# A change to a kernel

A Trainium2 kernel in raw Bass. Each change is traced through the code before it is run; then its result is given, and at the end why.

## The inputs

From the reference program:

~~~python
D_MODEL = 2048
BATCH = 1
SEQ = 256
DEPTH = 2
HEAD_DIM = 128
D_MIX = D_MODEL
N_HEADS_A = 10
N_HEADS_B = 6
N_HEADS_C = 8
N_HEADS_D = 8
IDX_HEADS = 16
IDX_DIM = 64
TOPK_MAX = 256
DILATED = ((128, 1), (512, 4), (2048, 16))
BLOCK = 128
ROPE_THETA = 10000.0
EPS = 1e-6
A_Q = N_HEADS_A * HEAD_DIM
IDX_Q = IDX_HEADS * IDX_DIM
B_W = N_HEADS_B * HEAD_DIM
C_W = N_HEADS_C * HEAD_DIM
D_W = N_HEADS_D * HEAD_DIM
SPLIT0 = (A_Q, HEAD_DIM, HEAD_DIM, IDX_Q, IDX_DIM, IDX_HEADS, B_W, B_W, B_W, D_MIX)
SPLIT1 = (C_W, C_W, C_W, D_W, D_W, D_W, N_HEADS_D, D_MIX)
IN0 = sum(SPLIT0)
IN1 = sum(SPLIT1)
F32 = jnp.float32
DEPTH_2 = 1
MIX_WIDTH = D_MODEL
NSA_HEADS = 8
NSA_KV_HEADS = 2
HEAD_DIM_2 = MIX_WIDTH // 2 // NSA_HEADS
NSA_WIDTH = NSA_HEADS * HEAD_DIM_2
GQA_GROUP = NSA_HEADS // NSA_KV_HEADS
KV_WIDTH = NSA_KV_HEADS * HEAD_DIM_2
ROPE_DIM = HEAD_DIM_2 // 4
ROPE_THETA_2 = 500000.0
CMP_LEN = 32
CMP_STRIDE = 16
CMP_HIDDEN = 2 * HEAD_DIM_2
SEL_LEN = 64
N_GATES = 3
def setup_inputs(seed=0):
    out = dict(first_inputs(seed))
    for name, value in second_inputs(seed + 1).items():
        if name != "x":
            out[name + "_2"] = value
    return out
def setup_inputs(seed=0):
    import zlib
    import numpy as np
    out = dict(_drawn_inputs(seed))
    spreads = {}
    factors = {'norm0': 3.512,
     'norm1': 4.839,
     'ff1_pre_g_2': 4.094,
     'ff1_post_g_2': 5.879,
     'mix_pre_g_2': 3.349,
     'mix_post_g_2': 13.265,
     'cmp_pos_k_2': 6.599,
     'nsa_gate_b_2': 46.309,
     'rg_b_a_2': 54.633,
     'rg_b_i_2': 40.988,
     'attn_out_g_2': 26.37,
     'rec_out_g_2': 26.669,
     'ff2_pre_g_2': 22.841,
     'ff2_post_g_2': 36.728,
     'ple_pre_g_2': 34.367,
     'ple_post_g_2': 25.248,
     'cmp_pos_v_2': 5.906,
     'conv_b_2': 4.946}
    for name, (base, spread) in spreads.items():
        noise = np.random.default_rng([zlib.crc32(name.encode()), seed]).standard_normal(out[name].shape)
        drawn = base * np.exp(spread * noise) if base else spread * noise
        out[name] = __import__('jax').numpy.asarray(drawn.astype(out[name].dtype))
    for name, factor in factors.items():
        out[name] = (out[name] * factor).astype(out[name].dtype)
    return out
~~~

## The kernel

This version passes the check below. Parts that the changes do not touch are left out, as marked.

~~~python
from contextlib import ExitStack
import numpy as np
import concourse.bass as bass
from concourse import mybir
F32 = mybir.dt.float32
F32R = mybir.dt.float32r
I32 = mybir.dt.int32
ACT = mybir.ActivationFunctionType
ALU = mybir.AluOpType
AX_X = mybir.AxisListType.X
P = 128
SEQ = 256
# ... lines 13 to 15 left out
BW = 512
UC = 4
UNIT = UC * BW
RAW = 4
PARTS = 2
DFF = 5632
FB = DFF // BW
HD = 128
# ... lines 24 to 45 left out
        both = np.stack([np.cos(ang), np.sin(ang)], 1).astype(np.float32)
# ... lines 47 to 65 left out
def build(nc, t):
    blocks, units_of, block_of = [], {}, {}
    def plan(w, c0, widths, chunks=KC):
        first = len(blocks)
# ... lines 70 to 72 left out
        return first
    def plan_other(units):
        return in_turn([(None, 0, 0, [None] * units)])
    def in_turn(several, turns=None):
        first = len(blocks)
        blocks.extend((None,) + b for b in several)
        if turns is None:
            turns = [n for n, b in enumerate(several) for _ in b[3]]
        for n in turns:
            b = first + n
            units_of.setdefault(b, []).append(len(block_of))
            block_of[len(block_of)] = (b, len(units_of[b]) - 1)
        for b in range(first, len(blocks)):
            blocks[b] = (units_of[b][0],) + blocks[b][1:]
        return first
    def out_blocks(w):
        k = [(c, UC) for c in range(0, KC, UC)]
        first = in_turn([(w, 0, BW, k), (w, BW, BW, k)], [0, 1] * 4)
        plan(w, 2 * BW, [BW] * 2)
        return first
# ... lines 93 to 123 left out
    PLE_GATE = plan(t["w_ple_gate_2"], 0, [BW] * 4)
    PROJ_LAST = plan(t["w_ple_proj_2"], 3 * BW, [BW], 2)
    KEPT = {PROJ_AT_FF: 0, PROJ_AT_FF + 1: 1, PROJ_AT_MIX: 2}
    N_UNITS = len(block_of)
# ... lines 128 to 135 stand in the diff
    pair_of, drains_before, drains = {}, {}, [0, 0]
    for b in range(len(blocks)):
        if b not in (FF1, FF2):
            beside_compressions = MIX_TOGETHER < b < MIX_Q and b not in CMP
# ... lines 140 to 142 left out
    turned_before, gained_before, n_turned, n_gained = {}, {}, 0, 0
    for name, steps, normed in (("n0", 8, True), ("y0", 8, False), ("n1", 8, True), ("y1", 8, False),
                                ("ff1", 8, True), ("h1", 2 * FB, False), ("mix", 8, True), ("attn", 4, True), ("p", 2, False),
                                ("ff2", 8, True), ("h2", 2 * FB, False), ("ple", 8, True)):
        turned_before[name], gained_before[name] = n_turned, n_gained
        n_turned += steps
        n_gained += steps if normed else 0
    with ExitStack() as ctx:
# ... lines 151 to 155 left out
        with nc.sbuf_tensor("w_lo", [P, RAW, UNIT], F32R) as w_lo:
            pass
        raw = sb("raw", [P, RAW, UNIT])
        w_hi = sb("w_hi", [P, RAW, UNIT], F32R)
# ... lines 160 to 172 left out
        with ExitStack() as parts_space:
# ... lines 174 to 177 left out
            xs_third = parts_space.enter_context(nc.sbuf_tensor("xs_third", [P, 1, 4, P], F32R))
            parts_space.enter_context(nc.sbuf_tensor("up_to_fourth", [P, 1024], F32))
            xs_fourth = parts_space.enter_context(nc.sbuf_tensor("xs_fourth", [P, 1, 4, P], F32R))
            parts_space.enter_context(nc.sbuf_tensor("up_to_first", [P, 3072], F32))
            xs_first = parts_space.enter_context(nc.sbuf_tensor("xs_first", [P, 2, 4, P], F32R))
        z = sb("z", [P, 2 * W1 + 48])
        with nc.sbuf_tensor("work", [P, 4096], F32) as work:
            pass
        with nc.sbuf_tensor("value_parts", [P, 32, 2, 32], F32R) as value_parts:
            pass
        with nc.sbuf_tensor("xs_lo", [P, 4, 4, P], F32R) as xs_lo:
            pass
        with nc.sbuf_tensor("xs", [P, 4, 4, P], F32) as xs:
# ... lines 191 to 193 left out
        with nc.sbuf_tensor("key_parts", [P, 32, 2, 32], F32R) as key_parts:
# ... lines 195 to 197 left out
        with nc.sbuf_tensor("forget_rest", [P, NT, SEQ], F32) as forget_rest:
# ... lines 199 to 206 left out
        ps = ctx.enter_context(nc.psum_tensor("ps", [P, 8, BW], F32))
# ... lines 208 to 228 left out
        GAIN = {"n0": 0, "n1": 16, "ff1": 32, "mix": 48, "attn": 64, "rec": 72, "ff2": 80, "ple": 96}
# ... lines 230 to 237 left out
        xs_runs = [(0, 2, xs_first), (2, 3, xs_third), (3, 4, xs_fourth)][0:max(1, NS - 1)]
# ... lines 239 to 241 left out
        x_pairs = lambda x, c, tt: x[:].rearrange("p (q c) n -> p q c n", c=UC)[:, SUMMED[0]:SUMMED[-1] + 1:SUMMED[1] - SUMMED[0], c, tt * P:(tt + 1) * P]
# ... lines 243 to 292 left out
        raw_landed = [sem(f"raw_landed_{j}") for j in range(RAW)]
# ... lines 294 to 296 left out
        parts_used = sem("parts_used")
        drained = [sem("even_drained"), sem("odd_drained")]
        st_scaled, st_turned, st_gained, st_hi, st_done = (
# ... lines 300 to 319 left out
        ff_tanh, ff_silu, hid_ready, added = (sem(n) for n in ("ff_tanh", "ff_silu", "hid_ready", "added"))
        xs_made, xs_hi_ready, xs_ready = sem("x_sums_made"), sem("x_sums_hi"), sem("x_sums_ready")
# ... lines 322 to 324 left out
        shared_done, p1_copied, rest_summed, rest_done, gates_summed, ups_summed = (
# ... lines 326 to 373 left out
            if b >= PLE_GATE:
                return ple_gate[:, :, c0:c0 + width]
            return res[:, :, c0:c0 + width]
# ... lines 377 to 383 stand in the diff
            pairs = count // 2
            if pairs >= 3:
                with eng.Fori(0, pairs) as i:
                    for r in range(2):
                        body(i * 2 + r, i, r)
            else:
                for n in range(2 * pairs):
                    body(n, n // 2, n % 2)
            for n in range(2 * pairs, count):
# ... lines 393 to 401 left out
        def landed_part(tile, u, j):
            b, place = block_of[u] if isinstance(u, int) else (FF1, 0)
            chunk = blocks[b][4][place]
            if chunk is None:
# ... lines 406 to 439 left out
        def keys_kept(n):
            return n >= 2 and jobs[n][0] is jobs[n - 2][0] and jobs[n][2] == jobs[n - 2][2]
# ... lines 442 to 469 left out
        def _(sp):
            def load(u, j, dst, src, first=False):
                if not first:
                    sp.wait_ge(parts_used, u - (RAW - 1))
                sp.dma_start(dst, src).then_inc(raw_landed[j], 16)
            def slot(j, chunks, width):
                return raw[:, j, :].rearrange("p (k n) -> p k n", k=UC)[:, 0:chunks, 0:width]
            def load_block(b):
                u, w, c0, width, units = blocks[b]
                for g, (k0, n) in enumerate(units):
# ... lines 480 to 491 left out
                    j = (u + g) % RAW
                    load(u + g, j, slot(j, n, width),
                         w[k0 * P:(k0 + n) * P, c0:c0 + width].rearrange("(k p) n -> p k n", p=P), u < RAW)
            def load_units(u0, u1):
                for u in range(u0, u1):
                    b, place = block_of[u]
                    _, w, c0, width, units = blocks[b]
                    j = u % RAW
                    if b in CMP:
                        w1 = t[("cmp_k_w1", "cmp_v_w1")[CMP.index(b)]]
# ... lines 502 to 507 left out
            def load_run(b, count):
                u, w, c0, width, units = blocks[b]
                def body(n, i, r):
                    for j, (k0, m) in enumerate(units):
# ... lines 512 to 514 left out
            def load_ff(b, gate, up, down, then):
                u0 = first_unit[b]
                def gate_up(u, i):
                    for m, w in enumerate((gate, up)):
# ... lines 519 to 521 left out
                def gate_and_up(u, i):
                    for j in range(4):
                        for m, w in enumerate((gate, up)):
                            slot_no = (2 * j + m) % RAW
# ... lines 526 to 531 left out
                gate_up(u0, 0)
                then()
                with sp.Fori(0, FB - 1) as i:
                    gate_and_up(i * 12 + (u0 + 8), i + 1)
                    down4(i * 12 + (u0 + 16), i)
                down4(u0 + 12 * FB - 4, FB - 1)
# ... lines 538 to 561 left out
            sp.wait_ge(parts_used, end_unit[CMP[0]])
# ... lines 563 to 614 left out
        def _(pe):
            at = [0]
            def unit(u, j, k0, n, width, bank, first, last, x=(x_hi, x_lo), half=None, low=None, mid=None):
                hi = w_hi[:, j, :].rearrange("p (k n) -> p k n", k=UC)
                lo = w_lo[:, j, :].rearrange("p (k n) -> p k n", k=UC)
                by_part = isinstance(u, int) and u < 2
                for c in range(n) if half is None else range(half * n // 2, (half + 1) * n // 2):
                    if mid and c == 1:
                        mid()
                    if by_part and c < n - 1:
                        pe.wait_ge(first_lo_ready, u * (UC - 1) + c + 1)
                    elif isinstance(u, int) and u in HALVED:
                        if c == 0:
                            pe.wait_ge(half_parts_ready, HALVED.index(u) + 1)
                        elif c == n // 2:
                            pe.wait_ge(parts_ready, u + 1)
                    elif by_part or c == 0:
                        pe.wait_ge(parts_ready, u + 1)
                    for tt in range(NT):
                        o = ps[:, bank + tt, 0:width]
                        s = slice(tt * P, (tt + 1) * P)
                        nc.tensor.matmul(o, x[0][:, k0 + c, s], hi[:, c, 0:width], start=first and c == 0, stop=False)
                        nc.tensor.matmul(o, x[0][:, k0 + c, s], lo[:, c, 0:width], start=False, stop=False)
                        if low is None:
                            m = nc.tensor.matmul(o, x[1][:, k0 + c, s], hi[:, c, 0:width], start=False,
                                                 stop=last and c == n - 1)
                if low is not None:
                    low()
                    for c in range(n):
                        for tt in range(NT):
                            m = nc.tensor.matmul(ps[:, bank + tt, 0:width], x[1][:, k0 + c, tt * P:(tt + 1) * P],
                                                 hi[:, c, 0:width], start=False, stop=last and c == n - 1)
                if half != 0:
                    m.then_inc(parts_used, 1)
            def unit_by_tile(u, j, k0, n, width, bank, first, last, x=(x_hi, x_lo), before=None, mid=None, low=None,
# ... lines 650 to 670 left out
                m.then_inc(parts_used, 1)
# ... lines 672 to 707 left out
            def turn(name, s, chunks, r=None, gain=False):
# ... lines 709 to 712 left out
                elif not isinstance(k, int) or k >= 2:
                    pe.wait_ge(st_done, k - 1)
# ... lines 715 to 721 left out
            def staged(name, g, next_unit):
                pe.wait_ge(st_hi, turned_before[name] + 2 * g + 2)
                next_unit(g, lambda: pe.wait_ge(st_done, turned_before[name] + 2 * g + 2))
# ... lines 725 to 733 left out
            def tiled_first_block(name, src, ready, next_unit, others=()):
# ... lines 735 to 747 left out
                for g in range(4):
                    def before(tt):
                        if tt and g < 3:
                            turn_tile(2 * g + 2)
                        pe.wait_ge(st_hi, turned_before[name] + 2 * g + tt + 1)
                    def low(tt):
                        pe.wait_ge(st_done, turned_before[name] + 2 * g + tt + 1)
# ... lines 755 to 835 left out
            def turn_y(layer, g):
                zz, c0 = ((z0, G0), (z1, G1))[layer]
                last = 16 * layer + 16
# ... lines 839 to 842 left out
                elif g == 1:
                    pe.wait_ge(qk_copied, last)
                    pe.wait_ge(negated, last)
                elif g == 2:
                    pe.wait_ge(probs_copied, last)
                    pe.wait_ge(out_written, last)
                else:
                    pe.wait_ge(st_done, turned_before[f"y{layer}"] + 4)
# ... lines 851 to 856 left out
            def next_y(layer):
                place = block_of[at[0]][1]
                s = turned_before[f"y{layer}"] + 2 * (place + 1)
                pe.wait_ge(st_hi if place else st_done, s)
                advance(1, low=lambda: pe.wait_ge(st_done, s))
# ... lines 862 to 908 left out
            def heads(n0, n1):
                for n in range(n0, n1):
# ... lines 911 to 928 left out
                    if n > n0:
# ... lines 930 to 956 left out
            first_block("n0", of_res, lambda s: pe.wait_ge(x_landed[s // 2] if s else x_first_tile_landed, 16),
# ... lines 958 to 976 left out
            for g in range(4):
                pe.wait_ge(idx_copied, g + 1)
                for tt, keys in enumerate((P, SEQ)):
# ... lines 980 to 1015 left out
            def first_gate_unit(b):
                def unit_of(g, low, before=None, mid=None):
# ... lines 1018 to 1020 left out
                    if before:
# ... lines 1022 to 1029 left out
                        unit_by_tile(u, u % RAW, g * UC, UC, BW, 2, g == 0, g == 3, before=before, mid=mid,
                                     low=low)
                    else:
                        unit(u, u % RAW, g * UC, UC, BW, 2, g == 0, g == 3, low=low)
                return unit_of
            def feed_forward(b, no, hname):
                u0 = first_unit[b]
                h0 = no * FB
                a0 = added_before(no)
                def product(u, bank):
                    for j in range(4):
                        unit(u + j, j, j * UC, UC, BW, bank, j == 0, j == 3)
# ... lines 1042 to 1047 left out
                                                    ident[:])
                        m.then_inc(st_turned, 1)
                def three(bank, held, moving, start=False, stop=False):
                    x, w = held, moving
# ... lines 1052 to 1058 stand in the diff
                    xsum = lambda m: [xs_hi[q][:, m], xs_lo[:, q, m]]
                    of = lambda w, c: [t[:, c] for t in w]
                    sums = lambda m: [t[:, m] for t in (ws_hi, ws_lo)]
                    def plain(bank, w):
                        for c in (2, 3):
                            for tt in range(NT):
# ... lines 1065 to 1071 stand in the diff
                        between()
# ... lines 1073 to 1078 stand in the diff
                    pe.wait_ge(ws_ready, n * 2 + 2)
                    three(3, x(1, 1), sums(2), False, p == 3).then_inc(ws_used, 1)
                    if before_rest:
                        before_rest()
                    pe.wait_ge(parts_ready, u + 1)
                    three(6, x(0, 0), of(gate, 0), first, last)
                    three(2, x(1, 0), of(gate, 1), False, p == 3).then_inc(parts_used, 1)
                    pe.wait_ge(parts_ready, u + 2)
                    m = three(7, xsum(2), of(up, 0), first, last)
                    if last:
                        m.then_inc(shared_done, 1)
                    m = three(0, xsum(3), of(up, 1))
                    if p == 3:
                        pe.wait_ge(plain_ready, n * 2 + 2)
                        m = plain(0, up)
                    m.then_inc(parts_used, 1)
# ... lines 1095 to 1102 stand in the diff
                        if last and j == 3:
                            last()
                        unit(u + j, j, 0, UC, BW, down_bank(i, j), True, True, (h_hi, h_lo))
                def turn_last():
# ... lines 1107 to 1112 left out
                def down_last(u):
                    pe.wait_ge(st_done, turned_before[hname] + 2 * FB)
                    for j in range(4):
                        pe.wait_ge(added, 4 * (FB - 1) + a0 + j - 1)
                        if j < 3:
                            unit(u + j, j, 0, UC, BW, 4 + 2 * (j % 2), True, True)
                        else:
                            unit_by_tile(u + j, j, 0, UC, BW, 4 + 2 * (j % 2), True, True, signal=True)
                def between_halves(i):
                    turn_hidden(i)
# ... lines 1123 to 1145 stand in the diff
            last_and_first_block("ff1", of_res, lambda s: pe.wait_ge(res_gained, s // 2 + 1), first_gate_unit(FF1))
            feed_forward(FF1, 0, "h1")
            def updated(no):
                return lambda s: pe.wait_ge(res_updated, 8 * no + s + 1)
            tiled_first_block("mix", of_res, updated(0), next_by_tile)
            def until(u):
                while at[0] < u:
# ... lines 1153 to 1156 left out
                    m = CMP.index(b)
                    j = at[0] % RAW
# ... lines 1159 to 1161 left out
                    if at[0] in HALVED:
                        pe.wait_ge(half_parts_ready, HALVED.index(at[0]) + 1)
# ... lines 1164 to 1173 left out
                    i.then_inc(parts_used, 1)
# ... lines 1175 to 1187 left out
            pe.wait_ge(st_done, turned_before["mix"] + 8)
            pe.wait_ge(rotated, 4)
            for m, c0 in enumerate((ZKC, ZVC)):
# ... lines 1191 to 1250 left out
            pe.wait_ge(st_done, turned_before["attn"] + 2)
            advance(1)
            pe.wait_ge(st_done, turned_before["attn"] + 4)
# ... lines 1254 to 1259 left out
            pe.wait_ge(st_done, turned_before["p"] + 2)
# ... lines 1261 to 1264 left out
            def product_of_tile(u, x, tt):
                b, place = block_of[u]
                _, _, _, width, units = blocks[b]
                j = u % RAW
# ... lines 1269 to 1272 left out
                for c in range(n):
                    first, last = place + c == 0, place == len(units) - 1 and c == n - 1
                    nc.tensor.matmul(o, x[0][:, k0 + c, s], hi[:, c, 0:width], start=first, stop=False)
                    nc.tensor.matmul(o, x[0][:, k0 + c, s], lo[:, c, 0:width], start=False, stop=False)
                    m = nc.tensor.matmul(o, x[1][:, k0 + c, s], hi[:, c, 0:width], start=False, stop=last)
# ... lines 1278 to 1284 left out
            product_of_tile(gate, (x_hi, x_lo), 1).then_inc(parts_used, 1)
            product_of_tile(proj, (p_hi, p_lo), 1).then_inc(parts_used, 1)
        @block.scalar
        def _(act):
# ... lines 1289 to 1316 left out
            def splits(u, j0, n):
                for k in range(n):
                    split_hi(u + k, (j0 + k) % RAW)
# ... lines 1320 to 1322 left out
            def drain(b):
# ... lines 1324 to 1331 left out
                act.wait_ge(parts_used, end_unit[b])
# ... lines 1333 to 1413 left out
            def run(b, count, zz, c0):
                u = first_unit[b]
                def body(n, i, r):
                    splits(n * 4 + (u + 2), 2, 4)
                    pair = pair_of[b + r]
                    act.wait_ge(parts_used, n * 4 + (u + 4))
# ... lines 1420 to 1449 left out
            def hi_group(name, g, gain=True):
                for s in (2 * g, 2 * g + 1):
                    dst = x_hi[:, g * UC:(g + 1) * UC, (s % 2) * P:(s % 2 + 1) * P]
                    if gain:
                        act.wait_ge(st_gained, gained_before[name] + s + 1)
                        nc.scalar.activation(dst, gained[:, s % 2], ACT.Copy).then_inc(st_hi, 1)
                    else:
                        act.wait_ge(st_turned, turned_before[name] + s + 1)
# ... lines 1458 to 1517 left out
            def copy_qk(n):
# ... lines 1519 to 1524 left out
                turned = slice(0, SEQ if keys_kept(n) else 2 * SEQ)
                nc.scalar.activation(qkT[:, n % 2, turned], ps[:, 7, turned], ACT.Copy).then_inc(qk_copied, 1)
# ... lines 1527 to 1575 left out
            def heads(n0, n1):
                held, rest, flush = lagging(advance)
                for n in range(n0, n1):
# ... lines 1579 to 1612 left out
            def mixer_heads():
# ... lines 1614 to 1616 left out
                for n in range(32, 48):
# ... lines 1618 to 1620 left out
                    if n == 36:
                        act.wait_ge(made["rec_ready"], 1)
                        act.wait_ge(parts_used, first_unit[MIX_Q2] + 2)
# ... lines 1624 to 1639 left out
            def y_hi(layer, g):
                for tt in range(NT):
                    s = 2 * g + tt
                    act.wait_ge(st_turned, turned_before[f"y{layer}"] + s + 1)
# ... lines 1644 to 1650 left out
            first_block("n0", norm=res_norm(x_there))
# ... lines 1652 to 1706 left out
            def feed_forward(b, no, hname):
                u0 = first_unit[b]
                h0 = no * FB
                def hidden_hi(i, dst=h_hi, bank=6):
                    for s in range(2):
                        act.wait_ge(st_turned, i * 2 + (turned_before[hname] + s + 1))
                        nc.scalar.activation(dst[:, 0:UC, s * P:(s + 1) * P],
                                             ps[:, bank + s, :].rearrange("p (k n) -> p k n", k=UC),
                                             ACT.Copy).then_inc(st_hi, 1)
                def gate_tanhs(u, i):
                    act.wait_ge(parts_used, u + 4)
                    if not isinstance(i, int) or i or h0:
# ... lines 1719 to 1722 left out
                def pair_hi(u, j, n):
                    for m in range(2):
                        act.wait_ge(raw_landed[j + m], u * 4 + (16 - 4 * j))
                        nc.scalar.activation(w_hi[:, j + m, UNIT // 2:], raw[:, j + m, UNIT // 2:],
                                             ACT.Copy).then_inc(plain_hi_ready, 1)
                    nc.scalar.activation(w_hi[:, j, 0:UNIT // 2], raw[:, j, 0:UNIT // 2], ACT.Copy).then_inc(hi_ready, 1)
                    act.wait_ge(ws_made, n * 4 + 2)
                    nc.scalar.activation(ws_hi[:, 0:2], ws[:, 0:2], ACT.Copy).then_inc(ws_hi_ready, 1)
                    act.wait_ge(ws_made, n * 4 + 4)
# ... lines 1732 to 1765 stand in the diff
                u = at[0] - 16
                splits(u + 10, 2, 3)
                hidden_hi(FB - 1, x_hi, 2)
                split_next(u + 13)
                split_next(at[0] - 2)
                for j in range(3):
                    if j < 2:
                        split_next(at[0] - 1 + j)
                    act.wait_ge(added, added_before(no) + 4 * (FB - 1) + j + 1)
                    tail_sums([out2[:, tt, j * BW:(j + 1) * BW] for tt in range(NT)], j, 2.0)
                for tt in range(NT):
                    act.wait_ge(tail_added, 2 * no + tt + 1)
# ... lines 1778 to 1780 left out
            def updated_norm(no):
                return res_norm(lambda g: act.wait_ge(res_updated, 8 * no + 2 * g + 2))
# ... lines 1783 to 1871 left out
            for s in range(2):
                act.wait_ge(st_turned, turned_before["p"] + s + 1)
# ... lines 1874 to 1880 left out
            act.wait_ge(parts_used, end_unit[MIX_OUT + 3])
# ... lines 1882 to 1890 left out
            for tt in range(NT):
                if tt == 0:
                    act.wait_ge(made["last_gate_tile"], 1)
                else:
                    nc.scalar.preload_act_table(ACT.Tanh)
                    act.wait_ge(parts_used, end_unit[b])
# ... lines 1897 to 1902 left out
        def _(dve):
# ... lines 1904 to 1912 left out
            def split_lo(u, j):
                if isinstance(u, int) and u in HALVED:
                    dve.wait_ge(half_hi_ready, HALVED.index(u) + 1)
# ... lines 1916 to 1932 left out
            def splits(u, j0, n):
                for k in range(n):
                    split_lo(u + k, (j0 + k) % RAW)
            def drain(b):
                kind = drain_kind[b]
                done = lambda: dve.wait_ge(parts_used, end_unit[b])
# ... lines 1939 to 1994 left out
            def reciprocal_root(dst=None):
                norms[0] += 1
                dve.wait_ge(root_ready, norms[0])
                if dst is not None:
                    V.reciprocal(dst, root).then_inc(rstd_ready, 1)
# ... lines 2000 to 2004 left out
            def lo_group(name, g, gain=True, between=None):
                banks = [ps[:, 6 + tt, :].rearrange("p (k n) -> p k n", k=UC) for tt in range(NT)]
                if gain:
                    for tt in range(NT):
                        dve.wait_ge(st_turned, turned_before[name] + 2 * g + tt + 1)
                        if g:
                            dve.wait_ge(st_done, turned_before[name] + 2 * g - 1 + tt)
# ... lines 2012 to 2016 left out
                for tt in range(NT):
                    dve.wait_ge(st_hi, turned_before[name] + 2 * g + tt + 1)
                    c = (slice(None), slice(g * UC, (g + 1) * UC), slice(tt * P, (tt + 1) * P))
                    V.tensor_tensor(x_lo[c], gained[:, tt] if gain else banks[tt], x_hi[c].bitcast(F32),
                                    ALU.subtract).then_inc(st_done, 1)
# ... lines 2022 to 2037 left out
            def gain_tile(name, g, tt):
                s = 2 * g + tt
                dve.wait_ge(st_turned, turned_before[name] + s + 1)
                if g:
                    dve.wait_ge(st_done, turned_before[name] + s - 1)
# ... lines 2043 to 2045 left out
            def lo_tile(name, g, tt):
                dve.wait_ge(st_hi, turned_before[name] + 2 * g + tt + 1)
                c = (slice(None), slice(g * UC, (g + 1) * UC), slice(tt * P, (tt + 1) * P))
                V.tensor_tensor(x_lo[c], gained[:, tt], x_hi[c].bitcast(F32), ALU.subtract).then_inc(st_done, 1)
            def tiled_first_block(name, update, norm, last, work_behind):
                first, second, third, fourth, fifth, sixth = work_behind
# ... lines 2052 to 2100 left out
            def rotate(zz, tt, c0, n, step, half, cos, sin, last=None):
# ... lines 2102 to 2112 left out
                else:
                    i.then_inc(last, 1)
# ... lines 2115 to 2152 left out
            def write_out(n):
# ... lines 2154 to 2164 left out
                for tt in range(NT):
                    if kind in ("selected", "window"):
                        dst = o_attn[:, tt, h * HD:(h + 1) * HD]
# ... lines 2168 to 2357 left out
            def y_lo(layer, g):
                for tt in range(NT):
                    s = 2 * g + tt
                    dve.wait_ge(st_hi, turned_before[f"y{layer}"] + s + 1)
                    c = (slice(None), slice(g * UC, (g + 1) * UC), slice(tt * P, (tt + 1) * P))
                    V.tensor_tensor(x_lo[c], ps[:, y_bank(layer, s), :].rearrange("p (k n) -> p k n", k=UC),
                                    x_hi[c].bitcast(F32), ALU.subtract).then_inc(st_done, 1)
            dve.wait_ge(cols_landed, 16)
            first_block("n0", norm=reciprocal_root)
# ... lines 2367 to 2484 left out
            def feed_forward(b, no, hname):
                u0 = first_unit[b]
                h0 = no * FB
                def hidden_lo(i, hi=h_hi, lo=h_lo, bank=6):
                    for s in range(2):
                        dve.wait_ge(st_hi, i * 2 + (turned_before[hname] + s + 1))
# ... lines 2491 to 2497 stand in the diff
                    xs_of = lambda m: xs[:, 0:NS, m]
                    step = [6 * no]
                    def done(ins):
                        step[0] += 1
                        ins.then_inc(xs_made, 1)
                        dve.wait_ge(xs_made, step[0])
                    V.tensor_tensor(xs_of(0), a[0, 1][0], a[1, 1][0], ALU.add)
                    V.tensor_tensor(xs_of(2), a[0, 0][0], a[0, 1][0], ALU.subtract)
                    done(V.tensor_tensor(low, a[0, 1][1], a[1, 1][1], ALU.add))
                    done(V.tensor_tensor(xs_of(0), xs_of(0), low, ALU.add))
                    V.tensor_tensor(xs_of(1), xs_of(0), a[0, 0][0], ALU.subtract)
                    done(V.tensor_tensor(low, a[0, 0][1], a[0, 1][1], ALU.subtract))
                    V.tensor_tensor(xs_of(2), xs_of(2), low, ALU.add)
                    done(V.tensor_tensor(xs_of(1), xs_of(1), a[0, 0][1], ALU.subtract))
                    done(V.tensor_tensor(xs_of(3), a[1, 0][0], xs_of(1), ALU.subtract))
                    done(V.tensor_tensor(xs_of(3), xs_of(3), a[1, 0][1], ALU.add))
                def x_sums_lo():
                    for k, (q0, q1, hi) in enumerate(xs_runs):
                        dve.wait_ge(xs_hi_ready, no * len(xs_runs) + k + 1)
                        V.tensor_tensor(xs_lo[:, q0:q1], xs[:, q0:q1], hi[:].bitcast(F32), ALU.subtract).then_inc(xs_ready, 1)
                def pair_plain_lo(j, n, halves=(0, 1)):
                    for m in halves:
                        dve.wait_ge(plain_hi_ready, n * 2 + (m + 1))
                        c = slice(UNIT // 2, UNIT)
                        V.tensor_tensor(w_lo[:, j + m, c], raw[:, j + m, c], w_hi[:, j + m, c].bitcast(F32),
                                        ALU.subtract).then_inc(plain_ready, 1)
                def pair_sums(j, n):
                    gate, up = (raw[:, j + m, 0:UNIT // 2].rearrange("p (k n) -> p k n", k=2) for m in (0, 1))
                    dve.wait_ge(plain_hi_ready, n * 2 + 2)
                    if not isinstance(n, int) or n:
                        dve.wait_ge(ws_used, n)
                    V.tensor_tensor(ws[:, 0], up[:, 0], gate[:, 0], ALU.subtract).then_inc(ws_made, 1)
                    dve.wait_ge(ws_made, n * 4 + 1)
                    V.tensor_tensor(ws[:, 1], up[:, 1], ws[:, 0], ALU.subtract).then_inc(ws_made, 1)
                    V.tensor_tensor(up[:, 0], up[:, 1], up[:, 0], ALU.subtract).then_inc(ws_made, 1)
                    dve.wait_ge(ws_made, n * 4 + 2)
                    V.tensor_tensor(ws[:, 2], gate[:, 1], ws[:, 1], ALU.subtract).then_inc(ws_made, 1)
                def pair_lo(u, j, n):
                    for m in range(2):
                        dve.wait_ge(hi_ready, u + (m + 1))
                        c = slice(0, UNIT // 2)
                        V.tensor_tensor(w_lo[:, j + m, c], raw[:, j + m, c], w_hi[:, j + m, c].bitcast(F32),
                                        ALU.subtract).then_inc(parts_ready, 1)
                def sums_lo(n):
                    dve.wait_ge(ws_made, n * 4 + 4)
                    for m, c in enumerate((slice(0, 2), slice(2, 3))):
                        dve.wait_ge(ws_hi_ready, n * 2 + (m + 1))
                        V.tensor_tensor(ws_lo[:, c], ws[:, c], ws_hi[:, c].bitcast(F32), ALU.subtract).then_inc(ws_ready, 1)
                def rests(i):
# ... lines 2547 to 2556 stand in the diff
                    c = i + (no * (FB - 1) + 1)
                    dve.wait_ge(parts_used, u + 8)
                    dve.wait_ge(rest_done, c)
# ... lines 2560 to 2565 left out
                    for tt in range(NT):
                        k = V.scalar_tensor_tensor(hid[:, tt], silu[:, tt], half_square[:, tt:tt + 1], up_rest[:, tt],
                                                   ALU.mult, ALU.mult)
                    k.then_inc(hid_ready, 1)
# ... lines 2570 to 2622 stand in the diff
                    pair_plain_lo(0, n)
                    down_added(u + 8, i, 2)
                    pair_sums(0, n)
                    sums_lo(n)
# ... lines 2627 to 2632 stand in the diff
                for j in range(4):
                    split_next(u + 10 + j)
                    down_added(u + 8, FB - 2, j)
                    if j == 2:
                        hidden_lo(FB - 1, x_hi, x_lo, 2)
                u = at[0] - 4
                dve.wait_ge(grow_landed, 32 * (no + 1))
                split_next(at[0] - 2)
                for j in range(3):
# ... lines 2642 to 2644 left out
                    dve.wait_ge(added, added_before(no) + 4 * (FB - 1) + j + 1)
                    if j < 2:
                        weighted(j)
                def last(tt):
                    if tt == 0:
                        dve.wait_ge(first_tile_done, 2 * no + 1)
                    else:
                        dve.wait_ge(parts_used, at[0])
# ... lines 2653 to 2659 left out
                def last_block(first):
                    def weigh(tt):
                        if tt:
                            dve.wait_ge(tail_added, 2 * no + 2)
                            link(weighted(3, (0 if first else 1,)))
                    return weigh
                return last, second_tile, (last_block(True), last_block(False))
            def nothing(tt=0):
                pass
            last, second_tile, last_block = feed_forward(FF1, 0, "h1")
# ... lines 2670 to 2673 left out
            tiled_first_block("mix", ff_update, reciprocal_root, last,
# ... lines 2675 to 2682 left out
            for m, pos in enumerate((POSK, POSV)):
# ... lines 2684 to 2705 left out
            for tap in range(4):
                for b in range(LB):
                    w = cols[:, CONV + 8 * tap + b:CONV + 8 * tap + b + 1]
                    src, dst = r_pad[:, b, tap:tap + SEQ], by_block(r1)[:, b, :]
                    if tap == 0:
                        i = V.tensor_scalar(dst, src, w, cols[:, CONVB + b:CONVB + b + 1], ALU.mult, ALU.add)
                    else:
                        i = V.scalar_tensor_tensor(dst, src, w, dst, ALU.mult, ALU.add)
# ... lines 2714 to 2772 left out
            def attention_gain(s):
                tt, g = s % 2, s // 2
                dve.wait_ge(st_turned, turned_before["attn"] + s + 1)
                if g:
                    dve.wait_ge(st_done, turned_before["attn"] + tt + 1)
# ... lines 2778 to 2787 left out
            for s in range(2):
                dve.wait_ge(st_hi, turned_before["p"] + s + 1)
                V.tensor_tensor(p_lo[:, :, s * P:(s + 1) * P],
                                ps[:, 6 + s, 0:2 * P].rearrange("p (k n) -> p k n", k=2),
                                p_hi[:, :, s * P:(s + 1) * P].bitcast(F32), ALU.subtract).then_inc(st_done, 1)
# ... lines 2793 to 2815 left out
            last, second_tile, last_block = feed_forward(FF2, 1, "h2")
# ... lines 2817 to 2825 left out
            def last_gated(tt):
                if tt == 0:
                    dve.wait_ge(first_tile_done, 4)
                else:
                    dve.wait_ge(parts_used, first_unit[b] + 1)
# ... lines 2831 to 2886 left out
~~~

## The check

Each version is built for the chip and then run in the instruction-level simulator with its race detector on. The run must end, and the outputs must be finite and agree with the reference within bounds. A version can fail by a data race, a semaphore race, a deadlock, NaN or inf, wrong values, a read of memory that it has not written, or a refusal by the build. The simulator fills memory that was never written with NaN and refuses most reads of bytes that still belong to an earlier tile.

## Change 1, to the kernel above

~~~diff
--- before.py
+++ after.py
@@ -128,8 +128,9 @@
     first_unit = [b[0] for b in blocks]
     TOGETHER = first_unit[MIX_TOGETHER]
     end_unit = [units_of[b][-1] + 1 for b in range(len(blocks))]
-    SUMMED = [0, 1, 2]
+    SUMMED, SUMMED_FIRST = [0, 1, 2, 3], [2, 3]
     NS = len(SUMMED)
+    NS_ALL = len(SUMMED_FIRST) + NS * (FB - 2)
     HALVED = sorted({first_unit[L1_REST] + 3, first_unit[L1_REST + 4] + 3, first_unit[L1_OUT + 1], first_unit[L1_OUT + 3],
                      first_unit[MIX_OUT + 3]} | set(range(TOGETHER, end_unit[CMP[0]] + 4))
                     | set(range(first_unit[MIX_Q2], first_unit[MIX_OUT])))
@@ -377,7 +378,11 @@
         def added_before(no):
             return no * 4 * FB + 2
         def down_bank(i, j):
-            return 4 + 2 * (j % 2 if isinstance(i, int) else (j + 1) % 2)
+            return 4 + 2 * (j % 2 if isinstance(i, int) and i == FB - 2 else (j + 1) % 2)
+        def summed_of(i):
+            return SUMMED_FIRST if isinstance(i, int) and i == 0 else SUMMED
+        def sums_before(no, i):
+            return no * NS_ALL if isinstance(i, int) and i == 0 else i * NS + (len(SUMMED_FIRST) - NS + no * NS_ALL)
         def summed(b):
             return ps[:, 2 * pair_of[b]:2 * pair_of[b] + 2, 0:blocks[b][3]]
         def each(eng, count, body):
@@ -1052,7 +1057,7 @@
                     nc.tensor.matmul(ps[:, bank, :], x[0], w[0], start=start, stop=False)
                     nc.tensor.matmul(ps[:, bank, :], x[0], w[1], start=False, stop=False)
                     return nc.tensor.matmul(ps[:, bank, :], x[1], w[0], start=False, stop=stop)
-                def summed_pair(u, p, n, between=None, before_rest=None):
+                def summed_pair(u, p, n, pairs, between=None, before_rest=None):
                     j, k0, q = 2 * p % RAW, p * UC, SUMMED.index(p)
                     gate, up = ([w[:, j + m, :].rearrange("p (k n) -> p k n", k=UC) for w in (w_hi, w_lo)] for m in (0, 1))
                     x = lambda c, tt: [t[:, k0 + c, tt * P:(tt + 1) * P] for t in (x_hi, x_lo)]
@@ -1065,7 +1070,7 @@
                                 m = three(bank + tt, x(c, tt), of(w, c), p == 0 and c == 2,
                                           bank == 0 and p == 3 and c == 3)
                         return m
-                    first, last = q == 0, q == NS - 1
+                    first, last = p == pairs[0], p == pairs[-1]
                     pe.wait_ge(plain_ready, n * 2 + 1)
                     plain(2, gate)
                     if between:
@@ -1073,6 +1078,8 @@
                     if p < 3:
                         pe.wait_ge(plain_ready, n * 2 + 2)
                         plain(0, up)
+                    if first and pairs is SUMMED_FIRST:
+                        pe.wait_ge(xs_ready, (no + 1) * len(xs_runs))
                     pe.wait_ge(ws_ready, n * 2 + 1)
                     three(4, xsum(0), sums(0), first, last)
                     three(5, xsum(1), sums(1), first, last)
@@ -1095,8 +1102,8 @@
                 def down(u, i, last=None):
                     for j in range(4):
                         if j == 0:
-                            pe.wait_ge(rest_summed, i * 2 + (no * 2 * (FB - 1) + 2))
-                        if j == (0 if isinstance(i, int) else 1):
+                            pe.wait_ge(rest_summed, i * 2 + (2 * no * (FB - 1) + 2))
+                        if j == (0 if down_bank(i, 0) == 4 else 1):
                             pe.wait_ge(rest_done, i + (no * (FB - 1) + 1))
                         if j >= 2:
                             pe.wait_ge(added, i * 4 + (a0 + j - 1))
@@ -1123,23 +1130,25 @@
                     pe.wait_ge(added, i * 4 + a0)
                 def block_of_hidden(i, last=None):
                     u = i * 12 + (u0 + 8)
-                    n = i * NS + no * NS * (FB - 1)
+                    pairs = summed_of(i)
+                    n = sums_before(no, i)
                     pe.wait_ge(ff_silu, i + (h0 + 1))
                     for p in range(4):
-                        if p == 0:
-                            summed_pair(u, 0, n, lambda: between_halves(i),
-                                        lambda: pe.wait_ge(st_done, i * 2 + (turned_before[hname] + 2)))
-                        elif p in SUMMED:
-                            summed_pair(u + 2 * p, p, n + SUMMED.index(p))
+                        between = (lambda: between_halves(i)) if p == 0 else None
+                        turned = (lambda: pe.wait_ge(st_done, i * 2 + (turned_before[hname] + 2))) if p == pairs[0] else None
+                        if p in pairs:
+                            summed_pair(u + 2 * p, p, n + pairs.index(p), pairs, between, turned)
                         else:
-                            unit(u + 2 * p, 2 * p % RAW, p * UC, UC, BW, 2, False, p == 3)
-                            unit(u + 2 * p + 1, 2 * p % RAW + 1, p * UC, UC, BW, 0, False, p == 3)
+                            unit(u + 2 * p, 2 * p % RAW, p * UC, UC, BW, 2, p == 0, p == 3)
+                            if between:
+                                between()
+                            unit(u + 2 * p + 1, 2 * p % RAW + 1, p * UC, UC, BW, 0, p == 0, p == 3)
                     down(u + 8, i, last)
                 all_drained(pe, b)
                 product(u0 + 4, 0)
-                pe.wait_ge(xs_ready, (no + 1) * len(xs_runs))
-                with pe.Fori(0, FB - 2) as i:
-                    block_of_hidden(i)
+                block_of_hidden(0)
+                with pe.Fori(0, FB - 3) as i:
+                    block_of_hidden(i + 1)
                 block_of_hidden(FB - 2, turn_last)
                 down_last(u0 + 12 * FB - 4)
                 at[0] = u0 + 12 * FB
@@ -1732,34 +1741,49 @@
                     nc.scalar.activation(ws_hi[:, 2], ws[:, 2], ACT.Copy).then_inc(ws_hi_ready, 1)
                     nc.scalar.activation(w_hi[:, j + 1, 0:UNIT // 2], raw[:, j + 1, 0:UNIT // 2],
                                          ACT.Copy).then_inc(hi_ready, 1)
-                n0 = no * NS * (FB - 1)
                 gate_tanhs(u0, 0)
                 splits(u0 + 6, 2, 2)
-                act.wait_ge(xs_made, 6 * (no + 1))
-                for k, (q0, q1, dst) in enumerate(xs_runs):
-                    nc.scalar.activation(dst[:], xs[:, q0:q1], ACT.Copy).then_inc(xs_hi_ready, 1)
-                pair_hi(u0 + 8, 0, n0)
+                splits(u0 + 8, 0, 2)
+                def x_sums_hi():
+                    act.wait_ge(xs_made, 6 * (no + 1))
+                    for k, (q0, q1, dst) in enumerate(xs_runs):
+                        nc.scalar.activation(dst[:], xs[:, q0:q1], ACT.Copy).then_inc(xs_hi_ready, 1)
                 def block_of_hidden(i):
                     u = i * 12 + (u0 + 8)
+                    pairs = summed_of(i)
+                    if pairs is SUMMED_FIRST:
+                        splits(u + 2, 2, 1)
                     hidden_hi(i)
                     for p in range(1, 4):
-                        if p in SUMMED:
-                            pair_hi(u + 2 * p, 2 * p % RAW, i * NS + (n0 + SUMMED.index(p)))
+                        if pairs is SUMMED_FIRST and p == pairs[0]:
+                            x_sums_hi()
+                        if p in pairs:
+                            pair_hi(u + 2 * p, 2 * p % RAW, sums_before(no, i) + pairs.index(p))
+                        elif pairs is SUMMED_FIRST and p == 1:
+                            splits(u + 3, 3, 1)
                         else:
                             splits(u + 2 * p, 2 * p % RAW, 2)
-                    act.wait_ge(parts_used, u + (2 * SUMMED[-1] + 1))
+                    if pairs[-1] == 3:
+                        splits(u + 8, 0, 1)
+                    act.wait_ge(parts_used, u + (2 * pairs[-1] + 1))
                     nc.scalar.activation(gate_rest[:, 0], ps[:, 6, :], ACT.Copy).then_inc(p1_copied, 1)
-                    splits(u + 8, 0, 2)
+                    if pairs[-1] == 3:
+                        splits(u + 9, 1, 1)
+                    else:
+                        splits(u + 8, 0, 2)
                     act.wait_ge(gates_summed, i + (no * (FB - 1) + 1))
                     act.wait_ge(hid_ready, i + (h0 + 1))
                     for tt in range(NT):
                         k = nc.scalar.activation(silu[:, tt], gate_rest[:, tt], ACT.Tanh, scale=half_rstd[:, tt:tt + 1])
                     k.then_inc(ff_tanh, 1)
-                with act.Fori(0, FB - 2) as i:
+                def whole_block(i):
                     block_of_hidden(i)
                     u = i * 12 + (u0 + 8)
                     splits(u + 10, 2, 2)
-                    pair_hi(u + 12, 0, i * NS + (n0 + NS))
+                    pair_hi(u + 12, 0, sums_before(no, i + 1))
+                whole_block(0)
+                with act.Fori(0, FB - 3) as i:
+                    whole_block(i + 1)
                 block_of_hidden(FB - 2)
                 nc.scalar.preload_act_table(ACT.Sqrt)
                 at[0] = u0 + 12 * FB
@@ -2491,7 +2515,6 @@
                         V.tensor_tensor(lo[:, 0:UC, s * P:(s + 1) * P],
                                         ps[:, bank + s, :].rearrange("p (k n) -> p k n", k=UC),
                                         hi[:, 0:UC, s * P:(s + 1) * P].bitcast(F32), ALU.subtract).then_inc(st_done, 1)
-                n0 = no * NS * (FB - 1)
                 def x_sums():
                     a = {(c, tt): [x_pairs(x, c, tt).bitcast(F32) for x in (x_hi, x_lo)] for c in range(2) for tt in range(2)}
                     low = gate_rest[:, 0, 0:NS * P].rearrange("p (q n) -> p q n", q=NS)
@@ -2547,10 +2570,10 @@
                     c = i + (no * (FB - 1) + 1)
                     dve.wait_ge(p1_copied, c)
                     V.tensor_tensor(up_rest[:, 0], gate_rest[:, 0], ps[:, 5, :], ALU.add).then_inc(rest_summed, 1)
-                    dve.wait_ge(rest_summed, i * 2 + (no * 2 * (FB - 1) + 1))
+                    dve.wait_ge(rest_summed, i * 2 + (2 * no * (FB - 1) + 1))
                     dve.wait_ge(shared_done, c)
                     V.tensor_tensor(gate_rest[:, 1], up_rest[:, 0], ps[:, 7, :], ALU.add).then_inc(rest_summed, 1)
-                    dve.wait_ge(rest_summed, i * 2 + (no * 2 * (FB - 1) + 2))
+                    dve.wait_ge(rest_summed, i * 2 + (2 * no * (FB - 1) + 2))
                     V.tensor_tensor(up_rest[:, 1], gate_rest[:, 1], ps[:, 4, :], ALU.add)
                     V.tensor_tensor(up_rest[:, 0], up_rest[:, 0], ps[:, 4, :], ALU.add).then_inc(rest_done, 1)
                 def summed_product(u, i):
@@ -2570,53 +2593,63 @@
                 def first_product():
                     dve.wait_ge(ff_tanh, h0 + 1)
                     V.scalar_tensor_tensor(silu, silu, 1.0, ps[:, 2:4, :], ALU.add, ALU.mult).then_inc(ff_silu, 1)
-                    pair_plain_lo(0, n0)
-                    pair_sums(0, n0)
+                    splits(u0 + 8, 0, 2)
                     dve.wait_ge(ff_silu, h0 + 1)
                     dve.wait_ge(parts_used, u0 + 8)
                     for tt in range(NT):
                         k = V.scalar_tensor_tensor(hid[:, tt], silu[:, tt], half_square[:, tt:tt + 1], ps[:, tt, :],
                                                    ALU.mult, ALU.mult)
                     k.then_inc(hid_ready, 1)
-                    sums_lo(n0)
-                    pair_lo(u0 + 8, 0, n0)
                 def down_added(u, i, j):
                     dve.wait_ge(parts_used, u + (j + 1))
                     bank = down_bank(i, j)
                     o = out2[:, :, j * BW:(j + 1) * BW]
                     V.tensor_tensor(o, o, ps[:, bank:bank + 2, :], ALU.add).then_inc(added, 1)
                 splits(u0 + 6, 2, 2)
-                x_sums()
-                x_sums_lo()
                 first_product()
                 dve.wait_ge(added, added_before(no))
                 def block_of_hidden(i):
                     u = i * 12 + (u0 + 8)
+                    pairs = summed_of(i)
+                    if pairs is SUMMED_FIRST:
+                        splits(u + 2, 2, 1)
+                        hidden_lo(i)
                     for p in range(1, 4):
                         j = 2 * p % RAW
-                        if p in SUMMED:
-                            n = i * NS + (n0 + SUMMED.index(p))
+                        at_first = pairs is SUMMED_FIRST and p == pairs[0]
+                        if at_first:
+                            x_sums()
+                        if p in pairs:
+                            n = sums_before(no, i) + pairs.index(p)
                             pair_plain_lo(j, n, (0, 1) if p < 3 else (0,))
                             pair_sums(j, n)
+                            if at_first:
+                                x_sums_lo()
                             sums_lo(n)
                             pair_lo(u + 2 * p, j, n)
                             if p == 3:
                                 pair_plain_lo(j, n, (1,))
+                        elif pairs is SUMMED_FIRST and p == 1:
+                            splits(u + 3, 3, 1)
                         else:
                             splits(u + 2 * p, j, 2)
-                    rests(i)
-                    splits(u + 8, 0, 2)
+                    if pairs[-1] == 3:
+                        splits(u + 8, 0, 1)
+                        rests(i)
+                        splits(u + 9, 1, 1)
+                    else:
+                        rests(i)
+                        splits(u + 8, 0, 2)
                     summed_product(u, i)
                 def weighted(j, tiles=range(NT)):
                     for tt in tiles:
                         c = slice(j * BW, (j + 1) * BW)
                         i = V.tensor_tensor(ff_weighted[:, tt, c], out2[:, tt, c], grow[:, c], ALU.mult)
                     return i
-                hidden_lo(0)
-                with dve.Fori(0, FB - 2) as i:
+                def whole_block(i):
                     block_of_hidden(i)
                     u = i * 12 + (u0 + 8)
-                    n = i * NS + (n0 + NS)
+                    n = sums_before(no, i + 1)
                     for j in range(2):
                         splits(u + (10 + j), 2 + j, 1)
                         down_added(u + 8, i, j)
@@ -2627,6 +2660,9 @@
                     down_added(u + 8, i, 3)
                     pair_lo(u + 12, 0, n)
                     hidden_lo(i + 1)
+                whole_block(0)
+                with dve.Fori(0, FB - 3) as i:
+                    whole_block(i + 1)
                 block_of_hidden(FB - 2)
                 at[0] = u0 + 12 * FB
                 u = at[0] - 16
~~~

### Trace

1. Hunks in order.
   - Constants: `SUMMED` becomes [0,1,2,3], `SUMMED_FIRST` = [2,3], NS = 4, and `NS_ALL` is new.
   - `down_bank` tests `i == FB - 2`. `summed_of` and `sums_before` are new.
   - `summed_pair` takes `pairs`; first and last come from it, and the `xs_ready` wait moves inside it.
   - `down`: the `rest_done` condition is restated through `down_bank`.
   - PE `block_of_hidden`: block 0 uses plain units for p = 0, 1. It is peeled, and the loop has FB-3 trips.
   - ACT: `x_sums_hi` moves into block 0. Units u0+8 and u0+9 become plain splits. The split of u+8 goes before the bank 6 copy.
   - DVE: `x_sums`, `x_sums_lo` and `hidden_lo(0)` move into block 0. The split of u+8 goes before `rests`.
   - The `rest_summed` expressions are only reordered.

2. Pair numbering. FB = 5632/512 = 11, so blocks 0..9 run through `block_of_hidden`. Block 0 has 2 pairs and blocks 1..9 have 4 each: 2+36 = 38, and `NS_ALL` = 2+4*9 = 38. `sums_before(0,0)` = 0, `sums_before(0,1)` = 4-2 = 2, `sums_before(0,9)` = 34 (pairs 34..37), and `sums_before(1,0)` = 38. In the loop, `whole_block(i + 1)` gives 2 for the first trip's block 1, and `sums_before(no, i + 1)` inside it names block 2's first pair, 6. Per pair, `plain_ready` gains 2, `ws_made` 4, `ws_ready` 2 and `ws_used` 1, which agrees with the waits `n * 2`, `n * 4` and `ws_used, n`. The numbering closes.

3. Shapes for NS = 4. `xs_runs` is cut `[0:max(1,NS - 1)]`, so it has three runs, the third being (3,4,xs_fourth). The tile xs_fourth is [P,1,4,P], matching `xs[:, 3:4]`. `xs` and `xs_lo` are [P,4,4,P], so index 3 is inside. `low = gate_rest[:, 0, 0:NS * P]` takes 512 columns, exactly one bank copy's width. `x_pairs` slices 0:4:1 on q, which has four values (16 chunks by UC). `xs_ready` and `xs_hi_ready` are counted by `len(xs_runs)`, so 3 per call. What else lives under xs_fourth is set by left-out lines. It was laid out, with its own gap, before the change.

4. Are `xs_lo` and `xs` one address? Each opens after a closed context, so both appear to start at the same place. `x_sums_lo` then writes `xs_lo[:, q0:q1]` over the same elements it reads, after `xs_hi_ready` for that run. Runs are disjoint, so no later run loses its source.

5. Block 0 on PE, u = u0+8. `ff_silu` frees banks 2 and 3, then `unit(u, ..., 2, p == 0, ...)` starts them. `between_halves(0)` follows, and only then does the up unit start banks 0 and 1. Can DVE still be reading banks 0 and 1 for `hid`? The hidden turn consumes `hid`, whose last product carries `hid_ready`, so those reads precede the up unit. Unit u+2, u+3 accumulate with first False. At p = 2 `plain(2, gate)` has start False (`p == 0 and c == 2`), which is right since p = 0 already started all four banks. Banks 4, 5, 6 and 7 get start through `first = p == pairs[0]`, once, and stop at p = 3.

6. Banks 6 and 7 hold the turned hidden block. `hidden_hi` and `hidden_lo` must finish before `three(6, ...)`. The `turned` callback now goes to p == pairs[0] = 2 as `before_rest`, waiting `st_done` at `turned_before + 2`, just ahead of `three(6`. Plain units of p = 0, 1 touch only banks 0..3. Banks 4 and 5 follow the `added` wait in `between_halves`. No bank overlap is left.

7. Cycle search in block 0.
   - ACT does splits u0+8, u0+9, then u0+10, then `hidden_hi(0)`, u0+11, `x_sums_hi`, pair 2, pair 3.
   - DVE does u0+8, u0+9, `hid`, u0+10, `hidden_lo(0)`, u0+11, `x_sums`, `pair_plain_lo`, `pair_sums`, `x_sums_lo`, `sums_lo`.
   - Raw slots follow `parts_used, u - (RAW - 1)`: u0+8 needs 5 units past u0, u0+9 needs 6, u0+10 needs 7 and u0+11 needs 8. `product(u0 + 4, 0)` supplies all of them, and its own units are split earlier.
   - `hidden_hi` needs the turn, which needs `hid` and unit u0+8's parts; both come earlier on DVE.
   - `x_sums_hi` waits `xs_made` at 6; `x_sums` calls `done` six times and waits only on itself.
   - `x_sums_lo` waits ACT's `xs_hi_ready`, which precedes `pair_hi`.
   - PE's `xs_ready` wait of 3*(no+1) comes after plain products, and DVE needs nothing from PE beyond them here. No cycle.

8. Scratch hazard: `x_sums` writes `gate_rest[:, 0]` in block 0, and ACT later writes the bank 6 copy there. ACT passed `xs_made` 6, after the last use of `low`, before that copy. For no = 1, the earlier readers that use the name `gate_rest` belong to FF1, a whole mixer earlier. The later position of `x_sums` also reads `x_hi` and `x_lo`, which hold the normed input until block FB-1's hidden goes into them. Closed.

9. Pair p = 3, slots 2 and 3. `pair_hi` waits `raw_landed[j+m]` at u*4+(16-4*2); with unit u ≡ 2 mod 4 that is 16 per load of the slot. DVE does plain half 0, sums, `pair_lo`, then plain half 1. PE uses gate, skips `plain(0, up)` at first, and ends with the wait `plain_ready, n * 2 + 2` before `plain(0, up)` and its `parts_used`. Thus raw slot 3 is not reloaded while half 1 is read. Stops fall on banks 0..3 by `p == 3`, and banks 4..7 by `last`.

10. End of block, p = 3 last. ACT splits u+8 in slot 0, which needs `parts_used` u+5 (p = 2's gate), then waits u+7, p = 3's gate unit. `three(6` precedes that increment, so bank 6 is complete. DVE splits u+8, then `rests` waits `p1_copied` and `shared_done`, with banks 5, 7, 4 complete. PE `down` for j = 0 needs parts of u+8, already made, and `rest_summed`. Unit u+9 comes after `p1_copied` on ACT and after `rests` on DVE. Parts still become ready in order u+6, u+7, u+8, u+9. If u+9's split sat before the copy it would need u+6 used, also available. No cycle.

11. Down banks. Block 0 now has int i, and `down_bank(0, 0)` = 6, (0,1) = 4, (0,2) = 6, (0,3) = 4. PE and DVE's `down_added` call the same function. j = 0 on banks 6, 7 needs both `rest_summed` steps, which follow the copy of 6 and the read of 7; j = 1 on bank 4 waits `rest_done`. Block 9 keeps 4, 6, 4, 6, and j = 0 there waits `rest_done`. Integer u in block 0 reaches `block_of[u]`; the last block already passes integers through the same splits.

12. Hand-over between blocks: `whole_block(0)` ends with pair 0 of block 1, n = 2, on both ACT and DVE, and with `hidden_lo(1)`. Trips 0..7 of the FB-3 loop are blocks 1..8, then block 9 is explicit. All three engines peel alike, while SP's loads keep their unit order.

13. Weighing: counts, banks, start flags and waits agree. The riskiest new access is xs_fourth together with `x_sums` in the middle of block 0; it is ordered by `pe.wait_ge(xs_ready, (no + 1) * len(xs_runs))`. The doubt that remains is the left-out placement of xs_fourth. The forecast is a pass.

Verdict before the run: it passes the check (chance of passing: 82 in 100).

### Result

The version failed with a data race.

~~~text
PsumBankConflict: PSUM bank conflict (core 0): DVE READ(ps) and the earlier PE WRITE(ps) both use PSUM bank 6, partitions 0-31, and nothing orders them: the earlier instruction is PE instruction #7419 and engine DVE is only synchronized with PE instructions through #7416.
Prior Instruction I-7120 :  PE Matmult out=[dt.float32@ps_set+3072:[[4096, 128], [1, 512]]] in=[dt.float32r@w_hi_set+2048:[[8192, 128], [1, 512]], dt.float32r@x_lo_set:[[4096, 128], [1, 128]]] start_tensor_calc=False stop_tensor_calc=False tile_size=(128, 128) tile_position=(0, 0) 
Current Instruction I-15172 : DVE TensorTensor wait:S[parts_used]>=285 out=[dt.float32@z_set+2048:[[16448, 128], [2048, 2], [1, 512]]] in=[dt.float32@z_set+2048:[[16448, 128], [2048, 2], [1, 512]], dt.float32@ps_set+3072:[[4096, 128], [1, 1024]]] op=AluOpType.add  update:S[added]++1
~~~

## Trying a fix

The DVE add waits `parts_used` at 285 and reads banks 6 and 7. The PE write to bank 6 takes slot 1 of `w_hi` and chunk 0 of `x_lo`: the third matmul of `down_last`'s unit j = 1, hence #7419 against #7416, the end of j = 0. `down_last` puts j = 0 on banks 4 and 5, as `4 + 2 * (j % 2)`. The DVE add of that block likely stands in left-out lines as `down_added` with FB - 1. The change narrowed `down_bank` to `i == FB - 2`, so FB - 1 = 10 falls to the other parity and j = 0 reads bank 6. Step 11 stopped at block 9. A repair in `down_bank` has to give both last blocks the old parity while block 0 keeps the loop's. Mending `down_bank` leaves `down_last` and the tail's other readers in step.

~~~diff
--- before.py
+++ after.py
@@ -379,5 +379,5 @@
             return no * 4 * FB + 2
         def down_bank(i, j):
-            return 4 + 2 * (j % 2 if isinstance(i, int) and i == FB - 2 else (j + 1) % 2)
+            return 4 + 2 * (j % 2 if isinstance(i, int) and i >= FB - 2 else (j + 1) % 2)
         def summed_of(i):
             return SUMMED_FIRST if isinstance(i, int) and i == 0 else SUMMED
~~~

With `i >= FB - 2`, blocks 9 and 10 use banks 4, 6, 4, 6 on both engines, and each add reads the bank that its `parts_used` count completes. Block 0 and the loop keep 6, 4, 6, 4. No count or space changes. The run had reached only the tail of FF1, so a fault in FF2, such as in the placement of `xs_fourth` or the pair numbers from 38 on, could still show. A pass is likely. Chance of passing: 86 in 100.

The patched version passed the check.

The pass confirms the cause: with blocks 9 and 10 back on banks 4, 6, 4, 6 the race is gone and no later fault shows in FF1 or FF2, though the patched version was not run on a chip. The patch cures the fault and gives up no part of the change. The tail's `down_added` call with FB - 1 was a guess at left-out lines, which the pass supports. Swapping the banks in `down_last` alone would not do. Its j = 0 would then fill bank 6, which block 9's j = 3 add reads, and its `added` wait for j = 0 is met before that add, so that wait would have to be raised as well.

## Why change 1 failed

A bank number written out by a producer and the one computed by its reader have to agree for every block, because the count of `parts_used` says which unit is complete and not which bank it filled. Before the change every integer `i` took the parity that `down_last` writes out. The `added` waits in `down_last` give no cover: for j = 1 the wait is for a count reached before the j = 0 add.

The kernel would go wrong on a chip too (not run): the Trainium skill's PSUM page says that a PE write and a VectorE read of one bank and quadrant at once raise an error and spoil the read. Even without an overlap the add would take the wrong bank.

The trace in hindsight. Step 11 evaluated `down_bank` for blocks 0 and 9 and took "PE and DVE's `down_added` call the same function" as agreement everywhere. Block FB - 1 was never evaluated, and the list of blocks in step 12 ended at "then block 9 is explicit".

The printed code showed that a further block exists. The DVE tail waits for `added_before(no) + 4 * (FB - 1) + j + 1`, so adds for block 10 must occur, and `down_added` is the printed function that increments `added`. Its PE side, `down_last`, does not call `down_bank`. Step 13's "counts, banks, start flags and waits agree" therefore did not hold for the banks of block 10. The riskiest item that step 13 named, xs_fourth, had no part in the failure, and the patched version passed with its placement untouched.

To carry over. When a condition in a bank-choosing helper is changed, evaluate it for every index that can reach it, the tail block included, and compare the result with producers that write the bank formula out by hand.
